# Offsetting the MoE loop's semaphore counts by one starting increment, and ordering the dense FFN's residual add by its own producer

A Trainium2 kernel in raw Bass, reviewed for correctness before it was run.

## The reference

~~~python
import math
import jax, jax.numpy as jnp
from jax import lax
import numpy as np
D_MODEL = 1024
BATCH = 1
SEQ = 256
DEPTH = 2
CHUNK = 64
GDN_HEADS = 4
GDN_DK = 128
GDN_DV = 128
CONV_K = 4
GDN_QK = GDN_HEADS * GDN_DK
GDN_V = GDN_HEADS * GDN_DV
CONV_CH = 2 * GDN_QK + GDN_V
SWA_Q_HEADS = 8
SWA_KV_HEADS = 2
SWA_HEAD_DIM = 64
SWA_Q = SWA_Q_HEADS * SWA_HEAD_DIM
SWA_KV = SWA_KV_HEADS * SWA_HEAD_DIM
WINDOW = 128
WINDOW_CHUNKS = WINDOW // CHUNK
ROT_DIM = SWA_HEAD_DIM // 4
ROPE_THETA = 500000.0
D_FF = 3584
N_EXPERTS = 8
TOP_K = 2
EPS = 1e-6
IN_SPLITS = (GDN_QK, GDN_QK, GDN_V, GDN_V, GDN_HEADS, GDN_HEADS,
             SWA_Q, SWA_KV, SWA_KV, D_MODEL, D_MODEL)
IN_WIDTH = sum(IN_SPLITS)
kernel_name = "hybrid_gdn_swa_moe_block"
def rmsnorm(x, w):
    x32 = x.astype(jnp.float32)
    y = x32 * lax.rsqrt(jnp.mean(x32 * x32, axis=-1, keepdims=True) + EPS)
    return (y * w.astype(jnp.float32)).astype(x.dtype)
def modulate(h, shift, scale):
    return h * (1.0 + scale[:, None, :]) + shift[:, None, :]
def l2norm(x):
    return x * lax.rsqrt(jnp.sum(x * x, axis=-1, keepdims=True) + EPS)
def causal_depthwise_conv(x, w):
    ch = x.shape[-1]
    return lax.conv_general_dilated(
        x, w[:, None, :].astype(x.dtype), window_strides=(1,), padding=[(CONV_K - 1, 0)],
        dimension_numbers=("NWC", "WIO", "NWC"), feature_group_count=ch)
def gated_delta_rule(q, k, v, g, beta):
    b_, seq, nh, dk = q.shape
    dv = v.shape[-1]
    n = seq // CHUNK
    to_c = lambda t: t.reshape(b_, n, CHUNK, nh, -1).transpose(0, 3, 1, 2, 4)
    q, k, v = to_c(q), to_c(k), to_c(v)
    g = g.reshape(b_, n, CHUNK, nh).transpose(0, 3, 1, 2)
    beta = beta.reshape(b_, n, CHUNK, nh).transpose(0, 3, 1, 2)
    g_cum = jnp.cumsum(g, axis=-1)
    idx = jnp.arange(CHUNK)
    incl = idx[:, None] >= idx[None, :]
    strict = idx[:, None] > idx[None, :]
    decay = jnp.exp(jnp.where(incl, g_cum[..., :, None] - g_cum[..., None, :], -jnp.inf))
    k_beta = k * beta[..., None]
    v_beta = v * beta[..., None]
    lmat = jnp.where(strict, jnp.einsum('bhncd,bhnsd->bhncs', k_beta, k) * decay, 0.0)
    eye = jnp.eye(CHUNK, dtype=q.dtype)
    t_mat = lax.linalg.triangular_solve(eye + lmat, jnp.broadcast_to(eye, lmat.shape),
                                        left_side=True, lower=True, unit_diagonal=True)
    u = jnp.einsum('bhncs,bhnse->bhnce', t_mat, v_beta)
    w = jnp.einsum('bhncs,bhnsd->bhncd', t_mat, k_beta * jnp.exp(g_cum)[..., None])
    attn_intra = jnp.where(incl, jnp.einsum('bhncd,bhnsd->bhncs', q, k) * decay, 0.0)
    g_last = g_cum[..., -1]
    k_to_end = k * jnp.exp(g_last[..., None] - g_cum)[..., None]
    q_decay = q * jnp.exp(g_cum)[..., None]
    mv = lambda t: jnp.moveaxis(t, 2, 0)
    xs = (mv(q_decay), mv(k_to_end), mv(u), mv(w), mv(attn_intra), mv(g_last))
    def step(state, inp):
        qd, kd, u_c, w_c, a_c, gl = inp
        v_new = u_c - jnp.einsum('bhcd,bhde->bhce', w_c, state)
        o = jnp.einsum('bhcd,bhde->bhce', qd, state) + jnp.einsum('bhcs,bhse->bhce', a_c, v_new)
        state = state * jnp.exp(gl)[..., None, None] + jnp.einsum('bhcd,bhce->bhde', kd, v_new)
        return state, o
    s0 = jnp.zeros((b_, nh, dk, dv), q.dtype)
    _, o = lax.scan(step, s0, xs)
    return o.transpose(1, 0, 3, 2, 4).reshape(b_, seq, nh, dv)
def partial_rope(x, positions):
    half = ROT_DIM // 2
    inv_freq = ROPE_THETA ** (-jnp.arange(0, ROT_DIM, 2, dtype=jnp.float32) / ROT_DIM)
    ang = positions.astype(jnp.float32)[..., None] * inv_freq
    cos = jnp.cos(ang)[:, :, None, :]
    sin = jnp.sin(ang)[:, :, None, :]
    xr = x[..., :ROT_DIM].astype(jnp.float32)
    x1, x2 = xr[..., :half], xr[..., half:]
    rot = jnp.concatenate([x1 * cos - x2 * sin, x2 * cos + x1 * sin], axis=-1)
    return jnp.concatenate([rot.astype(x.dtype), x[..., ROT_DIM:]], axis=-1)
def kv_band(t):
    b_, seq, hk, dh = t.shape
    n = seq // CHUNK
    tp = jnp.pad(t, ((0, 0), ((WINDOW_CHUNKS - 1) * CHUNK, 0), (0, 0), (0, 0)))
    parts = [tp[:, wi * CHUNK: wi * CHUNK + seq].reshape(b_, n, CHUNK, hk, dh)
             for wi in range(WINDOW_CHUNKS)]
    return jnp.concatenate(parts, axis=2)
def sliding_window_sink_attention(q, k, v, sinks):
    b_, seq, hq, dh = q.shape
    n = seq // CHUNK
    grp = SWA_Q_HEADS // SWA_KV_HEADS
    span = WINDOW_CHUNKS * CHUNK
    qc = q.reshape(b_, n, CHUNK, SWA_KV_HEADS, grp, dh)
    kb, vb = kv_band(k), kv_band(v)
    s = jnp.einsum('bnqhgd,bnkhd->bhgnqk', qc, kb).astype(jnp.float32) * (dh ** -0.5)
    kchunk = jnp.arange(n)[:, None] - (WINDOW_CHUNKS - 1) + jnp.arange(span)[None, :] // CHUNK
    s = jnp.where((kchunk >= 0)[:, None, :], s, -jnp.inf)
    sink = sinks.astype(jnp.float32).reshape(SWA_KV_HEADS, grp)[None, :, :, None, None]
    m = jnp.maximum(jnp.max(s, axis=-1), sink)
    p = jnp.exp(s - m[..., None])
    denom = jnp.sum(p, axis=-1) + jnp.exp(sink - m)
    p = (p / denom[..., None]).astype(v.dtype)
    o = jnp.einsum('bhgnqk,bnkhd->bnqhgd', p, vb)
    return o.reshape(b_, seq, hq, dh)
def token_mixer(h, positions, w_in, conv_w, a_log, dt_bias, gdn_norm_w, sinks,
                w_a_out, w_b_out, w_mix_out):
    b_, seq, _ = h.shape
    f32 = jnp.float32
    split_at = np.cumsum(IN_SPLITS)[:-1].tolist()
    (q_a, k_a, v_a, z_a, b_a, a_a, q_b, k_b, v_b, g_a, g_b) = jnp.split(h @ w_in, split_at, axis=-1)
    qkv = jax.nn.silu(causal_depthwise_conv(jnp.concatenate([q_a, k_a, v_a], axis=-1), conv_w))
    q_a, k_a, v_a = jnp.split(qkv, [GDN_QK, 2 * GDN_QK], axis=-1)
    q_a = l2norm(q_a.reshape(b_, seq, GDN_HEADS, GDN_DK).astype(f32)) * (GDN_DK ** -0.5)
    k_a = l2norm(k_a.reshape(b_, seq, GDN_HEADS, GDN_DK).astype(f32))
    v_a = v_a.reshape(b_, seq, GDN_HEADS, GDN_DV).astype(f32)
    beta = jax.nn.sigmoid(b_a.astype(f32))
    g = -jnp.exp(a_log.astype(f32)) * jax.nn.softplus(a_a.astype(f32) + dt_bias.astype(f32))
    o_a = gated_delta_rule(q_a, k_a, v_a, g, beta)
    o_a = rmsnorm(o_a, gdn_norm_w) * jax.nn.silu(z_a.reshape(b_, seq, GDN_HEADS, GDN_DV).astype(f32))
    o_a = o_a.reshape(b_, seq, GDN_V).astype(h.dtype)
    q_b = partial_rope(q_b.reshape(b_, seq, SWA_Q_HEADS, SWA_HEAD_DIM), positions)
    k_b = partial_rope(k_b.reshape(b_, seq, SWA_KV_HEADS, SWA_HEAD_DIM), positions)
    v_b = v_b.reshape(b_, seq, SWA_KV_HEADS, SWA_HEAD_DIM)
    o_b = sliding_window_sink_attention(q_b, k_b, v_b, sinks).reshape(b_, seq, SWA_Q)
    y = jax.nn.sigmoid(g_a) * (o_a @ w_a_out) + jax.nn.sigmoid(g_b) * (o_b @ w_b_out)
    return y @ w_mix_out
def swiglu(h, w_gate, w_up, w_down):
    return (jax.nn.silu(h @ w_gate) * (h @ w_up)) @ w_down
def moe_swiglu(h, router_w, router_b, w_gate, w_up, w_down):
    logits = (h @ router_w).astype(jnp.float32) + router_b.astype(jnp.float32)
    top_v, top_i = lax.top_k(logits, TOP_K)
    wts = jax.nn.softmax(top_v, axis=-1)
    combine = jnp.sum(jax.nn.one_hot(top_i, N_EXPERTS, dtype=jnp.float32) * wts[..., None], axis=-2)
    combine = combine.astype(h.dtype)
    out = jnp.zeros_like(h)
    for e in range(N_EXPERTS):
        out = out + combine[..., e:e + 1] * swiglu(h, w_gate[e], w_up[e], w_down[e])
    return out
def setup_inputs(seed: int = 0) -> dict:
    key = jax.random.key(seed)
    ks = iter(jax.random.split(key, 40))
    f32 = jnp.float32
    normal = lambda shape: jax.random.normal(next(ks), shape, f32)
    nrm = lambda shape, fan_in: normal(shape) * (fan_in ** -0.5)
    n_dense = (DEPTH + 1) // 2
    n_moe = DEPTH // 2
    x = normal((BATCH, SEQ, D_MODEL))
    c = normal((BATCH, D_MODEL))
    positions = (jax.random.randint(next(ks), (BATCH, 1), 0, 4096, dtype=jnp.int32)
                 + jnp.arange(SEQ, dtype=jnp.int32)[None, :])
    ada_w = nrm((DEPTH, D_MODEL, 6 * D_MODEL), D_MODEL)
    ada_b = 0.02 * normal((DEPTH, 6 * D_MODEL))
    norm_mix_w = 1.0 + 0.05 * normal((DEPTH, D_MODEL))
    norm_ffn_w = 1.0 + 0.05 * normal((DEPTH, D_MODEL))
    w_in = nrm((DEPTH, D_MODEL, IN_WIDTH), D_MODEL)
    conv_w = nrm((DEPTH, CONV_K, CONV_CH), CONV_K)
    a_log = jnp.log(jax.random.uniform(next(ks), (DEPTH, GDN_HEADS), f32, 1.0, 16.0))
    dt = jnp.exp(jax.random.uniform(next(ks), (DEPTH, GDN_HEADS), f32, math.log(1e-3), math.log(1e-1)))
    dt_bias = dt + jnp.log(-jnp.expm1(-dt))
    gdn_norm_w = 1.0 + 0.05 * normal((DEPTH, GDN_DV))
    sinks = 0.5 * normal((DEPTH, SWA_Q_HEADS))
    w_a_out = nrm((DEPTH, GDN_V, D_MODEL), GDN_V)
    w_b_out = nrm((DEPTH, SWA_Q, D_MODEL), SWA_Q)
    w_mix_out = nrm((DEPTH, D_MODEL, D_MODEL), D_MODEL)
    ffn_w_gate = nrm((n_dense, D_MODEL, D_FF), D_MODEL)
    ffn_w_up = nrm((n_dense, D_MODEL, D_FF), D_MODEL)
    ffn_w_down = nrm((n_dense, D_FF, D_MODEL), D_FF)
    router_w = nrm((n_moe, D_MODEL, N_EXPERTS), D_MODEL)
    router_b = 0.01 * normal((n_moe, N_EXPERTS))
    moe_w_gate = nrm((n_moe, N_EXPERTS, D_MODEL, D_FF), D_MODEL)
    moe_w_up = nrm((n_moe, N_EXPERTS, D_MODEL, D_FF), D_MODEL)
    moe_w_down = nrm((n_moe, N_EXPERTS, D_FF, D_MODEL), D_FF)
    final_norm_w = 1.0 + 0.05 * normal((D_MODEL,))
    return {"x": x, "c": c, "positions": positions, "ada_w": ada_w, "ada_b": ada_b,
            "norm_mix_w": norm_mix_w, "norm_ffn_w": norm_ffn_w, "w_in": w_in, "conv_w": conv_w,
            "a_log": a_log, "dt_bias": dt_bias, "gdn_norm_w": gdn_norm_w, "sinks": sinks,
            "w_a_out": w_a_out, "w_b_out": w_b_out, "w_mix_out": w_mix_out,
            "ffn_w_gate": ffn_w_gate, "ffn_w_up": ffn_w_up, "ffn_w_down": ffn_w_down,
            "router_w": router_w, "router_b": router_b, "moe_w_gate": moe_w_gate,
            "moe_w_up": moe_w_up, "moe_w_down": moe_w_down, "final_norm_w": final_norm_w}
def reference(x, c, positions, ada_w, ada_b, norm_mix_w, norm_ffn_w, w_in, conv_w, a_log,
              dt_bias, gdn_norm_w, sinks, w_a_out, w_b_out, w_mix_out, ffn_w_gate, ffn_w_up,
              ffn_w_down, router_w, router_b, moe_w_gate, moe_w_up, moe_w_down, final_norm_w):
    c_act = jax.nn.silu(c)
    for layer in range(DEPTH):
        ada = c_act @ ada_w[layer] + ada_b[layer]
        sh1, sc1, gt1, sh2, sc2, gt2 = jnp.split(ada, 6, axis=-1)
        h = modulate(rmsnorm(x, norm_mix_w[layer]), sh1, sc1)
        x = x + gt1[:, None, :] * token_mixer(
            h, positions, w_in[layer], conv_w[layer], a_log[layer], dt_bias[layer],
            gdn_norm_w[layer], sinks[layer], w_a_out[layer], w_b_out[layer], w_mix_out[layer])
        h = modulate(rmsnorm(x, norm_ffn_w[layer]), sh2, sc2)
        j = layer // 2
        if layer % 2 == 0:
            f = swiglu(h, ffn_w_gate[j], ffn_w_up[j], ffn_w_down[j])
        else:
            f = moe_swiglu(h, router_w[j], router_b[j], moe_w_gate[j], moe_w_up[j], moe_w_down[j])
        x = x + gt2[:, None, :] * f
    return rmsnorm(x, final_norm_w)
_drawn_inputs = setup_inputs
def setup_inputs(seed=0):
    import zlib
    import numpy as np
    out = dict(_drawn_inputs(seed))
    spreads = {}
    factors = {'sinks': 8.0, 'router_b': 4.231}
    for name, (base, spread) in spreads.items():
        noise = np.random.default_rng([zlib.crc32(name.encode()), seed]).standard_normal(out[name].shape)
        drawn = base * np.exp(spread * noise) if base else spread * noise
        out[name] = __import__('jax').numpy.asarray(drawn.astype(out[name].dtype))
    for name, factor in factors.items():
        out[name] = (out[name] * factor).astype(out[name].dtype)
    return out
~~~

## The kernel before

This version passed the check below.

Parts that the change does not touch are left out, as marked.

~~~python
import math
from contextlib import ExitStack
import numpy as np
import concourse.bass as bass
from concourse import mybir
F32 = mybir.dt.float32
F32R = mybir.dt.float32r
BF16 = mybir.dt.bfloat16
I32 = mybir.dt.int32
ALU = mybir.AluOpType
ACT = mybir.ActivationFunctionType
AX = mybir.AxisListType
P = 128
EPS = 1e-6
NEG = -1e30
CHUNK = 64
ROPE_THETA = 500000.0
def build_program(nc, x, c, positions, ada_w, ada_b, norm_mix_w, norm_ffn_w, w_in, conv_w, a_log,
                  dt_bias, gdn_norm_w, sinks, w_a_out, w_b_out, w_mix_out, ffn_w_gate, ffn_w_up,
                  ffn_w_down, router_w, router_b, moe_w_gate, moe_w_up, moe_w_down, final_norm_w, out):
    D = x.shape[2]
    T = x.shape[1]
    L = ada_w.shape[0]
    KO = D // P
    TB = T // P
    NCH = T // CHUNK
    H = a_log.shape[1]
    DK = P
    NQH = sinks.shape[1]
    DH = CHUNK
    G = 2
    J = NQH // G
    F = ffn_w_gate.shape[2]
    E = moe_w_gate.shape[1]
    FC = F // 512
    ROT = DH // 4
    HALF = ROT // 2
    C_SWA = 4 * H * DK + 2 * H
    C_GATE = C_SWA + NQH * DH + 2 * G * DH
    C_BA = 4 * H * DK
    CTAPS = conv_w.shape[1]
    assert (D, T, L, H, NQH, E) == (1024, 256, 2, 4, 8, 8) and F % 512 == 0
    PAD = CTAPS - 1
    RAWW = T + PAD
    RING = 6
    UW = 2048
# ... lines 47 to 81 left out
    MU = 6 * FC
    NS_PRE, NS_MOE = 2, 3
# ... lines 84 to 119 left out
    with ctx:
        def sb(name, shape, dt=F32, where=ctx):
            return where.enter_context(nc.sbuf_tensor(name, shape, dt))
        def sem(name):
            return ctx.enter_context(nc.semaphore(name))
        ps = [ctx.enter_context(nc.psum_tensor(f"bank{b}", [P, 512], F32)) for b in range(8)]
# ... lines 126 to 199 left out
        KB = wk(11008, H, T)
        EG = wk(12032, H, T)
        ED = wk(13056, H, T)
        g_rows = [wk(14080, TB, 512), wk(15104, TB, 512), wk(16128, TB, 512)]
        LT = wk(14080, TB * H, P)
        AT = wk(15104, TB * H, P)
        U = wk(16128, TB * H, P)
        X = wk(8192, TB * H, P)
        XT = wk(9216, TB * H, P)
# ... lines 209 to 213 left out
        OT = wk(8192, H, T)
# ... lines 215 to 383 left out
        SETUP_IN = 16 * (2 * L + 4)
        SETUP_B = 16 * (7 + TB)
# ... lines 386 to 389 left out
        COL_NM, COL_NF, COL_CONV = 0, L * KO, 2 * L * KO
        COL_AB, COL_C, COL_GN = P, P + L * 48, P + L * 48 + KO
        att_reader = ["a"] * 3 + ["d"] * 2 + ["a"] * 2 + ["d"] * 2 + ["d"] * 4 + ["a"] * 4 + ["d"] * 2
        T_SCORE, T_TURN, T_PV = (3, 9), (5, 13), (7, 17)
        NTASK = len(att_reader)
        NATT_A = att_reader.count("a")
        NATT_D = att_reader.count("d")
        def att_freed(eng, l, t):
            r = att_reader[t]
            n = att_reader[:t + 1].count(r) + l * (NATT_A if r == "a" else NATT_D)
            eng.wait_ge(att_a if r == "a" else att_d, n)
        block = ctx.enter_context(nc.Block())
        @block.sync
# ... lines 403 to 479 left out
        def _(pool):
# ... lines 481 to 495 left out
            for i in range(HALF):
                for k in range(2):
                    link(pool.memset(invf[:, k * HALF + i:k * HALF + i + 1],
                                     float(np.float32(ROPE_THETA) ** np.float32(-2.0 * i / ROT))))
            pool.tensor_copy(one_c[:], ones[:, 0:1]).then_inc(consts, 1)
            for m, base, cm, step in ((incl_blk, 0, -1, 1), (after_blk, -1, 1, -1), (before_blk, -1, -1, 1)):
                link(pool.memset(m[:], 1.0))
# ... lines 503 to 544 left out
        def _(act):
# ... lines 546 to 551 left out
            def hi(n, u_wait, ring_slot, buf, free):
                act.wait_ge(landed[ring_slot], u_wait)
                if free is not None:
                    act.wait_ge(split_used, free)
                act.copy(w_hi[buf][:], ring[:, ring_slot, :]).then_inc(hi_ready, 1)
            def ahead(key, by=1):
                upto = min(s_of[key] + by, S0 - 1)
# ... lines 559 to 566 left out
            def norm(m, tmp):
                for tb in range(TB):
                    act.activation(tmp[:, tb * 4:(tb + 1) * 4, :].rearrange("p a b -> p (a b)"), xs[:, tb, :],
                                   ACT.Square, accum_out=stat[:, tb:tb + 1]).then_inc(ssq, 1)
                act.wait_ge(ssq, 2 * m + 2)
                act.activation(stat[:, 2:4], stat[:, 0:2], ACT.Sqrt, bias=eps_c[:, 0:1],
                               scale=1.0 / D).then_inc(rstd_s, 1)
            def h_high(m, tmp):
                for kp in range(4):
                    act.wait_ge(hmod, 4 * m + kp + 1)
                    act.copy(hT_hi[:, 2 * kp:2 * kp + 2, :], tmp[:, 2 * kp:2 * kp + 2, :]).then_inc(h_hi_s, 1)
            act.wait_ge(cols_s, 1)
            act.activation(c_silu[:], cols[:, COL_C:COL_C + KO], ACT.Silu).then_inc(csil, 1)
            act.wait_ge(rope_pre, 1)
            act.activation(rope[:].rearrange("p t k e -> p (t k e)"), ang[:, 5, :], ACT.Sin).then_inc(rope_s, 1)
            act.copy(ba_hi[:].rearrange("p l k n -> p (l k n)"), ba_raw).then_inc(small_hi, 1)
            act.copy(rw_hi[:].rearrange("p k n -> p (k n)"), rw_raw).then_inc(small_hi, 1)
            for l in range(L):
                if l == 0:
# ... lines 586 to 600 left out
                for j in range(6):
                    product(("qkvz", l, j))
                    if j >= 2:
                        act.wait_ge(conv_s, 6 * l + j - 1)
                    act.copy(raw[j % 2][:, :, PAD:], ps[j % 2][:].rearrange("p (a b) -> p a b", a=2)).then_inc(raw_s, 1)
                    if j:
                        silu_of(j - 1)
# ... lines 608 to 617 left out
                for tb in range(TB):
                    act.copy(a_qk[:, tb, NQH:NQH + G, :],
                             ps[tb][:, 0:P].rearrange("p (g d) -> p g d", g=G)).then_inc(sw_s, 1)
                    act.copy(a_v[:, tb, :], ps[tb][:, P:2 * P]).then_inc(sw_s, 1)
                for j in range(4):
                    act.wait_ge(l2_ps, 4 * l + j + 1)
# ... lines 624 to 630 left out
                if l == 0:
                    act.activation(head_rows[:, 2 * L * H:3 * L * H], head_rows[:, 0:L * H], ACT.Exp)
                act.activation(gb[:, 4], gb[:, 4], ACT.Ln, bias=one_c[:, 0:1]).then_inc(beta_e, 1)
                def att(t):
                    act.wait_ge(att_ps, NTASK * l + t + 1)
# ... lines 636 to 639 left out
                att(2)
                act.copy(a_kT, ps[2][:, 0:T]).then_inc(att_a, 1)
                for tb in range(TB):
                    keys = P * (tb + 1)
# ... lines 644 to 676 left out
                for n in range(4):
                    act.wait_ge(tok_ps, 4 * l + n + 1)
                    dst = (v_tok, k_tok)[n // 2][:, n % 2]
                    act.copy(dst.rearrange("p h d -> p (h d)"), ps[2 + n][:]).then_inc(tok_s, 1)
                for j in range(5):
                    gate(j)
                for n in range(NCH):
# ... lines 684 to 686 left out
                    act.wait_ge(vn_ps, NCH * l + n + 1)
                    act.copy(v_new[rows].rearrange("p h d -> p (h d)"), ps[5][rows, :]).then_inc(vn_s, 1)
                    act.wait_ge(o_ps, NCH * l + n + 1)
                    act.copy(OT[:, :, n * CHUNK:(n + 1) * CHUNK],
                             ps[7][:, 0:H * CHUNK].rearrange("p (h c) -> p h c", h=H)).then_inc(o_s, 1)
                    if n < 3:
# ... lines 693 to 702 left out
                act.wait_ge(oaf, l + 1)
                act.copy(oa_hi[:], OT).then_inc(oa_h, 1)
                for cc in range(2):
                    ahead(("wb", l, cc), 1)
                    act.wait_ge(yb_s, 4 * l + 3 + cc)
                    act.copy(hT_hi[:, 4 * cc:4 * cc + 4, :], y_sum[:, 4 * cc:4 * cc + 4, :]).then_inc(y_hi_s, 1)
                ahead(("mix", l, 1, 1), 1)
                act.wait_ge(mix_s, 4 * (l + 1))
                if l == 0:
# ... lines 712 to 720 left out
                    def f_high(i):
                        if i >= 2:
                            ahead(("fd", i - 2), 1)
                            act.wait_ge(split_used, s_of[("fd", i - 2)] + 1)
                        act.wait_ge(fh_s, i + 1)
                        act.copy(f_hi[i % 2][:], f_h[:]).then_inc(fhh_s, 1)
                    for i in range(2 * FC):
                        f_silu(i)
                        ahead(("fu", i), 1)
                        f_high(i)
                    ahead(("qkvz", 1, 0), 0)
            act.wait_ge(mix_s, 4 * L)
            norm(3, e_tmp)
            h_high(3, e_tmp)
            act.wait_ge(lg_s, 1)
            act.activation(lg[:, 8, :, 0:1], lg[:, 8, :, 0:1], ACT.Exp).then_inc(lge_s, 1)
            act.wait_ge(ga_s, 2)
            act.copy(xg_hi[:], e_xf[:]).then_inc(xgh_s, 1)
            act.wait_ge(route_s, 1)
            n_items = act.value_load(meta[0:1, 0:1], min_val=E, max_val=E + 3)
            def copy_y(i):
                act.wait_ge(cb_ps, 4 * i)
                act.wait_ge(split_used, S0 + MU * i)
                for n in range(2):
                    act.copy(e_y[:, n * 512:(n + 1) * 512], ps[6 + n][:]).then_inc(y_c, 1)
            with act.Fori(0, n_items) as i:
                def split(p):
                    act.wait_ge(landed[p % RING],
                                16 * (MU // RING) * i + (level[p % RING] + 16 * (p // RING + 1)))
                    act.wait_ge(split_used, MU * i + (S0 + p - NS_MOE + 1))
                    act.copy(w_hi[p % NS_MOE][:], ring[:, p % RING, :]).then_inc(hi_ready, 1)
                split(0)
                split(1)
                copy_y(i)
                for p, (kind, fc, half) in enumerate(moe_units):
                    if p + 2 < MU:
                        split(p + 2)
                    if kind == "g" and half == 1:
                        act.wait_ge(split_used, MU * i + (S0 + p + 1))
                        act.wait_ge(mh_s, FC * i + max(fc - 1, 0))
                        act.activation(e_g[fc % 2][:], ps[2 * (fc % 2)][:], ACT.Silu).then_inc(ms_s, 1)
                    f = turned_after.get(p)
                    if f is not None:
                        act.wait_ge(mt_ps, FC * i + f + 1)
                        act.wait_ge(split_used, MU * i + (S0 + (mp[("d", f - 2, 1)] + 1 if f >= 2 else 0)))
                        act.copy(h_hi[f % 2][:].rearrange("p a b -> p (a b)"), ps[4][:]).then_inc(mhh_s, 1)
                    if (kind, fc, half) == ("d", FC - 2, 1):
                        act.wait_ge(ga_s, 2 * i + 4)
                        act.wait_ge(split_used, MU * i + (S0 + mp[("u", FC - 1, 1)] + 1))
                        act.copy(xg_hi[:], e_xf[:]).then_inc(xgh_s, 1)
            copy_y(n_items)
            act.wait_ge(xf_s, 2)
            norm(4, e_tmp)
        @block.tensor
        def _(pe):
            def by_token(o, xh, xl, wh, wl, start, stop):
                pe.matmul(o, xh, wh, start=start, stop=False)
                pe.matmul(o, xh, wl, start=False, stop=False)
                return pe.matmul(o, xl, wh, start=False, stop=stop)
            def by_channel(o, wh, wl, xh, xl, start, stop):
                pe.matmul(o, wh, xh, start=start, stop=False)
                pe.matmul(o, wh, xl, start=False, stop=False)
                return pe.matmul(o, wl, xh, start=False, stop=stop)
            def parts(key, k):
                pe.wait_ge(taken, u_of[key] + 1)
# ... lines 786 to 806 left out
            def gate_row(n, dg, banks):
                pe.wait_ge(gtd_s, n)
                for k in range(2):
                    ins = pe.matmul(ps[banks[k]][:], ones[:],
                                    dg[:, 4 * k:4 * k + 4, :].rearrange("p a b -> p (a b)"), start=True, stop=True)
                ins.then_inc(gt_ps, 1)
# ... lines 813 to 816 left out
            for l in range(L):
                if l == 1:
                    pe.wait_ge(fh_s, 2 * FC)
                    pe.wait_ge(xf_s, 1)
                else:
                    pe.wait_ge(cols_s, 1)
                acc = m_acc if l == 0 else f_acc
                for q in range(12):
                    pe.wait_ge(taken, u_of[("ada", l, q, 1)] + 1)
                    for t in range(4):
                        ins = pe.matmul(ps[0][:, 4 * q + t:4 * q + t + 1], acc[:, q, t * P:(t + 1) * P],
                                        ones[:, 0:1], start=True, stop=True)
                ins.then_inc(ada_ps, 1)
                turn_x(2 * l, m_xn)
# ... lines 831 to 837 left out
                def l2(j):
                    pe.wait_ge(sq_s, 4 * l + j + 1)
                    pe.matmul(ps[4 + j][:], ones[:], sq[j % 2], start=True, stop=True).then_inc(l2_ps, 1)
                pe.wait_ge(ada_s, l + 1)
                for j in range(8):
# ... lines 843 to 1014 left out
                for n in range(2):
                    ins = pe.matmul(ps[4 + n][:], ones[:], o_sq[:, 2 * n:2 * n + 2, :].rearrange("p a b -> p (a b)"),
                                    start=True, stop=True)
                ins.then_inc(on_ps, 1)
                pe.wait_ge(gate_s, 8 * (l + 1))
                for br, (xh, xl, ready) in enumerate(((oa_hi, oa_lo, oa_s), (ob_hi, ob_lo, att_d))):
                    pe.wait_ge(ready, (l + 1) * (NATT_D if br else 1))
                    for cc in range(2):
                        wh, wl = parts((("wa", "wb")[br], l, cc), 4)
# ... lines 1024 to 1044 left out
                if l == 0:
                    turn_x(1, f_xn)
                    pe.wait_ge(h_s, 8)
                    def f_down(i):
                        wh, wl = parts(("fd", i), 2)
                        pe.wait_ge(fhl_s, i + 1)
                        for tb in range(TB):
                            for hf in range(2):
                                for ft in range(2):
                                    cs = slice(hf * 512, (hf + 1) * 512)
                                    ins = by_token(ps[4 + 2 * tb + hf][:], f_hi[i % 2][:, ft, tokens(tb)],
                                                   f_lo[i % 2][:, ft, tokens(tb)], wh[:, ft, cs], wl[:, ft, cs],
                                                   i == 0 and ft == 0, i == 2 * FC - 1 and ft == 1)
                        ins.then_inc(split_used, 1)
                    for i in range(2 * FC):
                        if i >= 2:
                            pe.wait_ge(fs_s, i - 1)
# ... lines 1062 to 1065 left out
                        if i:
                            f_down(i - 1)
                    f_down(2 * FC - 1)
                    gate_row(2, f_dg, (0, 1))
            turn_x(3, e_xn)
            pe.wait_ge(h_s, 16)
            for tb in range(TB):
                for ko in range(KO):
                    ins = by_token(ps[2][:, E * tb:E * (tb + 1)], hT_hi[:, ko, tokens(tb)], hT_lo[:, ko, tokens(tb)],
                                   rw_hi[:, ko, :], rw_lo[:, ko, :], ko == 0, ko == KO - 1)
            ins.then_inc(logit_ps, 1)
            pe.wait_ge(upper_s, 1)
            pe.matmul(ps[3][:, 0:P], ones[:], upper[:], start=True, stop=True).then_inc(logit_ps, 1)
            pe.wait_ge(sel_s, 1)
            sel = [lg[:, 6, tb, :] for tb in range(TB)]
            pe.matmul(ps[5][:, 0:E], upper[:], sel[0], start=True, stop=True)
            pe.matmul(ps[5][:, E:2 * E], ones[:], sel[0], start=True, stop=False)
            pe.matmul(ps[5][:, E:2 * E], upper[:], sel[1], start=False, stop=True)
            pe.matmul(ps[5][:, 2 * E:3 * E], ones[:], sel[0], start=True, stop=False)
            pe.matmul(ps[5][:, 2 * E:3 * E], ones[:], sel[1], start=False, stop=True).then_inc(pos_ps, 1)
            pe.wait_ge(route_s, 1)
            n_items = pe.value_load(meta[0:1, 0:1], min_val=E, max_val=E + 3)
            def gather(piece, done):
                pe.wait_ge(ga_s, done)
                for k in range(4):
                    for tb in range(TB):
                        ko = 4 * piece + k
                        ins = pe.matmul(ps[5][:, k * P:(k + 1) * P], e_xn[:, tb, ko * P:(ko + 1) * P],
                                        e_p[:, tb, :], start=tb == 0, stop=tb == TB - 1)
                ins.then_inc(ga_ps, 1)
            def combine(i, k):
                tb, hf = divmod(k, 2)
                if k == 0:
                    pe.wait_ge(y_c, 2 * i + 2)
                    pe.wait_ge(pwt_s, i + 1)
                    pe.wait_ge(ga_s, 2 * i + 2)
                pe.wait_ge(cb_s, 4 * i + k)
                pe.matmul(ps[5][:], e_pwT[:, tokens(tb)], e_y[:, hf * 512:(hf + 1) * 512],
                          start=True, stop=True).then_inc(cb_ps, 1)
            pe.wait_ge(p_s, 1)
            gather(0, 0)
            gather(1, 1)
            with pe.Fori(0, n_items) as i:
                for p, (kind, fc, half) in enumerate(moe_units):
                    b = p % NS_MOE
                    pe.wait_ge(taken, MU * i + (U0 + p + 1))
                    if kind in "gu":
                        if p == 0:
                            pe.wait_ge(xg_s, i + 1)
                        if half == 0:
                            pe.wait_ge(ms_s if kind == "g" else mh_s, FC * i + max(fc - 1, 0))
                        wh, wl = (w[b][:].rearrange("p (k n) -> p k n", k=4) for w in (w_hi, w_lo))
                        bank = ps[2 * (fc % 2) + (kind == "u")]
                        for kk in range(4):
                            ko = 4 * half + kk
                            ins = by_token(bank[:], xg_hi[:, ko, :], xg_lo[:, ko, :], wh[:, kk, :], wl[:, kk, :],
                                           ko == 0, ko == KO - 1)
                    else:
                        if half == 0:
                            pe.wait_ge(mhl_s, FC * i + (fc + 1))
                            if fc == 0:
                                pe.wait_ge(y_c, 2 * i + 2)
                        wh, wl = (w[b][:].rearrange("p (k n) -> p k n", k=2) for w in (w_hi, w_lo))
                        for hf in range(2):
                            for ft in range(2):
                                f = 2 * half + ft
                                cs = slice(hf * 512, (hf + 1) * 512)
                                ins = by_token(ps[6 + hf][:], h_hi[fc % 2][:, f, :], h_lo[fc % 2][:, f, :],
                                               wh[:, ft, cs], wl[:, ft, cs], fc == 0 and f == 0,
                                               fc == FC - 1 and f == 3)
                    ins.then_inc(split_used, 1)
                    if p < 4:
                        combine(i, p)
                    f = turned_after.get(p)
                    if f is not None:
                        pe.wait_ge(mh_s, FC * i + (f + 1))
                        pe.wait_ge(mhl_s, FC * i + f)
                        for k in range(4):
                            ins = pe.transpose(ps[4][:, k * P:(k + 1) * P], e_h[f % 2][:, k * P:(k + 1) * P], ident[:])
                        ins.then_inc(mt_ps, 1)
                    if p == mp[("g", 2, 0)]:
                        pe.wait_ge(pw_s, i + 1)
                        pe.wait_ge(cb_s, 4 * i + 4)
                        for tb in range(TB):
                            ins = pe.transpose(ps[5][:, tb * P:(tb + 1) * P], e_pw[:, tb, :], ident[:])
                        ins.then_inc(pwt_ps, 1)
                    if p == mp[("g", 4, 0)]:
                        pe.wait_ge(p_s, i + 2)
                        pe.wait_ge(pwt_s, i + 2)
                        gather(0, 2 * i + 2)
                    if p == mp[("g", 4, 1)]:
                        gather(1, 2 * i + 3)
            for k in range(4):
                combine(n_items, k)
            gate_row(4, e_dg, (0, 1))
        @block.vector
        def _(dve):
            n_chain = [0]
            def mark(ins):
                n_chain[0] += 1
                ins.then_inc(dve_c, 1)
                return n_chain[0]
            def link(ins):
                dve.wait_ge(dve_c, mark(ins))
            def f32(t):
                return t.bitcast(F32)
# ... lines 1172 to 1174 left out
            def take(u):
# ... lines 1176 to 1182 left out
                l, q, kh = key[1:]
                acc = (m_acc if l == 0 else f_acc)[:, q, :]
                dve.wait_ge(landed[u % RING], landed_at[u])
                dve.wait_ge(taken, u)
                w = ring[:, u % RING, :].rearrange("p (k n) -> p k n", k=4)
                for kk in range(4):
                    ck = c_silu[:, 4 * kh + kk:4 * kh + kk + 1]
                    if kh == 0 and kk == 0:
                        ins = dve.tensor_scalar(acc, w[:, kk, :], ck, None, ALU.mult)
                    else:
                        ins = dve.scalar_tensor_tensor(acc, w[:, kk, :], ck, acc, ALU.mult, ALU.add)
                    if kk < 3:
                        link(ins)
                    else:
                        ins.then_inc(taken, 1)
            def take_upto(u):
# ... lines 1199 to 1206 left out
            def norm(m, xn):
                l, which = divmod(m, 2)
                w_at = (COL_NF if which else COL_NM) + l * KO
                link(dve.scalar_tensor_tensor(wsc[:], adac[:, l, (1 + 3 * which) * KO:(2 + 3 * which) * KO], 1.0,
                                              cols[:, w_at:w_at + KO], ALU.add, ALU.mult))
                dve.wait_ge(rstd_s, m + 1)
                link(dve.reciprocal(stat[:, 4:6], stat[:, 2:4]))
                for tb in range(TB):
                    dve.tensor_scalar(xn[:, tb, :], xs[:, tb, :], stat[:, 4 + tb:5 + tb], None,
# ... lines 1216 to 1261 left out
            dve.tensor_scalar(ang[:, 5, :], ang[:, 0, :], 3.1415925, -3.1415925, ALU.min,
                              ALU.max).then_inc(rope_pre, 1)
            dve.wait_ge(small_hi, 2)
            dve.tensor_tensor(ba_lo[:].rearrange("p l k n -> p (l k n)"), ba_raw,
# ... lines 1266 to 1270 left out
            for l in range(L):
# ... lines 1272 to 1284 left out
                link(dve.tensor_tensor(gb[:, 2], ba[:, :, H:2 * H],
                                       wide(head_rows[:, (L + l) * H:(L + l + 1) * H], [P, TB, H], 1), ALU.add))
                dve.scalar_tensor_tensor(gb[:, 3], gb[:, 2], -1.0, gb[:, 2], ALU.mult, ALU.max).then_inc(beta_a, 1)
                for j in range(6):
                    ahead(("qkvz", l, j), 1)
# ... lines 1290 to 1293 left out
                    for tap in range(CTAPS):
                        for t in range(2):
# ... lines 1296 to 1299 left out
                            else:
                                dve.wait_ge(dve_c, at[t])
                                ins = dve.scalar_tensor_tensor(cv[j % 2][:, t, :], src, cols[:, cc:cc + 1],
                                                               cv[j % 2][:, t, :], ALU.mult, ALU.add)
# ... lines 1304 to 1399 left out
                for n in range(NCH):
# ... lines 1401 to 1407 left out
                    if n < NCH - 1:
                        ahead(("gate", l, 5 + n), 0)
                        dve.wait_ge(su_ps, 3 * l + n + 1)
                        if n == 0:
                            dve.tensor_copy(state.rearrange("p h d -> p (h d)"), ps[6][:]).then_inc(st_s, 1)
                        else:
                            dve.wait_ge(st_s, 3 * l + n)
                            for h in range(H):
# ... lines 1416 to 1426 left out
                for br in range(2):
                    for cc in range(2):
                        product((("wa", "wb")[br], l, cc), 1)
                        for n in range(2):
                            got = ps[4 * br + 2 * cc + n][:].rearrange("p (a b) -> p a b", a=2)
                            gate = gate_sb[:, 8 * br + 4 * cc + 2 * n:8 * br + 4 * cc + 2 * n + 2, :]
                            to = (y_tmp[:, 2 * n:2 * n + 2, :] if br
                                  else y_sum[:, 4 * cc + 2 * n:4 * cc + 2 * n + 2, :])
                            ins = dve.tensor_tensor(to, got, gate, ALU.mult)
                        if br:
# ... lines 1437 to 1449 left out
                for cc in range(2):
                    product(("mix", l, cc, 1), 1)
                    cs = slice(cc * 512, (cc + 1) * 512)
                    for tb in range(TB):
                        ins = dve.tensor_tensor(m_xt[:, tb, :], ps[2 * cc + tb][:], m_gt[:, cs], ALU.mult)
                    link(ins)
                    for tb in range(TB):
                        dve.tensor_tensor(xs[:, tb, cs], xs[:, tb, cs], m_xt[:, tb, :], ALU.add).then_inc(mix_s, 1)
                dve.wait_ge(mix_s, 4 * (l + 1))
                if l == 0:
                    norm(1, f_xn)
                    modulate(1, f_tmp)
                    for i in range(2 * FC):
                        ahead(("fg", i), 1)
                        dve.wait_ge(fs_s, i + 1)
                        product(("fu", i), 1)
                        if i:
                            dve.wait_ge(fhh_s, i)
                        dve.tensor_tensor(f_h[:].rearrange("p a b -> p (a b)"), f_g[i % 2][:].rearrange("p a b -> p (a b)"),
                                          ps[2 * (i % 2) + 1][:], ALU.mult).then_inc(fh_s, 1)
                        dve.wait_ge(fhh_s, i + 1)
                        dve.tensor_tensor(f_lo[i % 2][:], f_h[:], f32(f_hi[i % 2][:]), ALU.subtract).then_inc(fhl_s, 1)
                    gate_diag(2, 0, 5, f_dg[:])
                    product(("fd", 2 * FC - 1), 1)
                    gate_copy(2, f_gt, (0, 1))
                    for tb in range(TB):
                        for hf in range(2):
                            cs = slice(hf * 512, (hf + 1) * 512)
                            dve.tensor_tensor(f_xn[:, tb, cs], ps[4 + 2 * tb + hf][:], f_gt[:, cs], ALU.mult)
                        ins = mark(dve.memset(f_dg[:, 0, 0:1], 0.0))
                        dve.wait_ge(dve_c, ins)
                        ins = dve.tensor_tensor(xs[:, tb, :], xs[:, tb, :], f_xn[:, tb, :], ALU.add)
                        if tb == TB - 1:
                            ins.then_inc(xf_s, 1)
                    dve.wait_ge(xf_s, 1)
            norm(3, e_xn)
            modulate(3, e_tmp)
            by_tok = [P, TB, E]
            dve.wait_ge(logit_ps, 1)
            link(dve.tensor_tensor(lg[:, 0], ps[2][:, 0:TB * E].rearrange("p (t e) -> p t e", t=TB),
                                   wide(rb_row[:], by_tok, 1), ALU.add))
            dve.wait_ge(logit_ps, 2)
            link(dve.tensor_copy(slots[:], ps[3][:, 0:P]))
            link(dve.tensor_scalar(rsm[:, 0, :], slots[:, 0:E], -1.0, float(E), ALU.mult, ALU.add))
            def first_max(src, top, dst):
                link(dve.tensor_reduce(top, src, AX.X, ALU.max))
                link(dve.tensor_tensor(lg[:, 1], src, top.to_broadcast(by_tok), ALU.is_equal))
                link(dve.tensor_tensor(lg[:, 1], lg[:, 1], wide(rsm[:, 0, :], by_tok, 1), ALU.mult))
                link(dve.tensor_reduce(lg[:, 10, :, 0:1], lg[:, 1], AX.X, ALU.max))
                link(dve.tensor_tensor(dst, lg[:, 1], lg[:, 10, :, 0:1].to_broadcast(by_tok), ALU.is_equal))
            top1, top2 = lg[:, 5, :, 0:1], lg[:, 11, :, 0:1]
# ... lines 1501 to 1548 left out
                                            ALU.is_equal, ALU.mult)
                ins.then_inc(pw_s, 1)
            def gathered(piece, n):
                dve.wait_ge(ga_ps, n)
                for k in range(4):
                    ko = 4 * piece + k
                    ins = dve.tensor_scalar(e_xf[:, ko, :], ps[5][:, k * P:(k + 1) * P], wsc[:, ko:ko + 1],
                                            adac[:, 1, 3 * KO + ko:3 * KO + ko + 1], ALU.mult, ALU.add)
                ins.then_inc(ga_s, 1)
            def gathered_low(n):
                dve.wait_ge(xgh_s, n)
                dve.tensor_tensor(xg_lo[:], e_xf[:], f32(xg_hi[:]), ALU.subtract).then_inc(xg_s, 1)
            def combined(i, k):
                tb, hf = divmod(k, 2)
                cs = slice(hf * 512, (hf + 1) * 512)
                dve.wait_ge(cb_ps, 4 * i + (k + 1))
                dve.tensor_tensor(e_acc[:, tb, cs], e_acc[:, tb, cs], ps[5][:], ALU.add).then_inc(cb_s, 1)
            perm(0, 1)
            gathered(0, 1)
            gathered(1, 2)
            gathered_low(1)
            dve.wait_ge(route_s, 1)
            n_items = dve.value_load(meta[0:1, 0:1], min_val=E, max_val=E + 3)
            with dve.Fori(0, n_items) as i:
                def low(p):
                    dve.wait_ge(hi_ready, MU * i + (S0 + p + 1))
                    dve.tensor_tensor(w_lo[p % NS_MOE][:], ring[:, p % RING, :], f32(w_hi[p % NS_MOE][:]),
                                      ALU.subtract).then_inc(taken, 1)
                low(0)
                low(1)
                for p, (kind, fc, half) in enumerate(moe_units):
                    if p + 2 < MU:
                        low(p + 2)
                    if p < 4:
                        combined(i, p)
                    if p == mp[("g", 1, 0)]:
                        weighted_perm(i, 2 * i + 2)
                    if p == mp[("g", 3, 0)]:
                        dve.wait_ge(ga_ps, 2 * i + 2)
                        perm(i + 1, 2 * i + 3)
                    if kind == "u" and half == 1:
                        dve.wait_ge(ms_s, FC * i + (fc + 1))
                        dve.wait_ge(split_used, MU * i + (S0 + p + 1))
                        dve.wait_ge(mt_ps, FC * i + max(fc - 1, 0))
                        dve.tensor_tensor(e_h[fc % 2][:], e_g[fc % 2][:], ps[2 * (fc % 2) + 1][:],
                                          ALU.mult).then_inc(mh_s, 1)
                    f = turned_after.get(p)
                    if f is not None:
                        dve.wait_ge(mhh_s, FC * i + (f + 1))
                        dve.tensor_tensor(h_lo[f % 2][:].rearrange("p a b -> p (a b)"), ps[4][:],
                                          f32(h_hi[f % 2][:]).rearrange("p a b -> p (a b)"),
                                          ALU.subtract).then_inc(mhl_s, 1)
                    if p == mp[("g", 2, 0)]:
                        dve.wait_ge(pwt_ps, i + 1)
                        dve.tensor_copy(e_pwT[:], ps[5][:, 0:T]).then_inc(pwt_s, 1)
                    if p == mp[("g", 4, 0)]:
                        gathered(0, 2 * i + 3)
                    if p == mp[("g", 4, 1)]:
                        gathered(1, 2 * i + 4)
                    if (kind, fc, half) == ("d", FC - 2, 1):
                        gathered_low(i + 2)
            for k in range(4):
                combined(n_items, k)
            gate_diag(4, 1, 5, e_dg[:])
            gate_copy(4, e_gt, (0, 1))
            dve.wait_ge(cb_s, 4 * n_items + 4)
            link(dve.tensor_tensor(e_acc[:], e_acc[:], wide(e_gt[:], [P, TB, D], 1), ALU.mult))
            dve.tensor_tensor(xs[:], xs[:], e_acc[:], ALU.add).then_inc(xf_s, 1)
            dve.wait_ge(xf_s, 2)
            dve.wait_ge(rstd_s, 5)
            link(dve.reciprocal(stat[:, 4:6], stat[:, 2:4]))
            dve.wait_ge(fin_s, 16)
            for tb in range(TB):
                ins = dve.scalar_tensor_tensor(e_acc[:, tb, :], xs[:, tb, :], stat[:, 4 + tb:5 + tb], fw_row[:],
                                               ALU.mult, ALU.mult)
            ins.then_inc(out_s, 1)
INPUTS = ["x", "c", "positions", "ada_w", "ada_b", "norm_mix_w", "norm_ffn_w", "w_in", "conv_w", "a_log",
          "dt_bias", "gdn_norm_w", "sinks", "w_a_out", "w_b_out", "w_mix_out", "ffn_w_gate", "ffn_w_up",
          "ffn_w_down", "router_w", "router_b", "moe_w_gate", "moe_w_up", "moe_w_down", "final_norm_w"]
def kernel(**inputs):
    import concourse.bacc as bacc
    from concourse.bass_utils import run_bass_kernel_spmd
    nc = bacc.Bacc("TRN2", target_bir_lowering=False, num_devices=1)
    arrays, args = {}, []
    for name in INPUTS:
        a = np.ascontiguousarray(inputs[name])
        arrays[f"in_{name}_dram"] = a
        args.append(nc.dram_tensor(f"in_{name}_dram", a.shape, mybir.dt.from_np(a.dtype),
                                   kind="ExternalInput").ap())
    shape = tuple(inputs["x"].shape)
    args.append(nc.dram_tensor("out_dram", shape, F32, kind="ExternalOutput").ap())
# ... lines 1640 to 1643 left out
~~~

## The change

In the expert loop, six semaphores (`ms_s`, `mh_s`, `mhl_s`, `mt_ps`, `cb_ps`, `cb_s`) were waited on with register-computed values that could be zero on the first trip. The change gives each of them one increment before the loop, from the engine that increments it inside the loop, and raises every wait on it by one. First-trip waits then have a positive target and the same ordering as before. In the dense FFN epilogue, a dummy memset used as a completion marker is replaced by a link on the second multiply itself.

~~~diff
--- before.py
+++ after.py
@@ -735,12 +735,13 @@
             act.wait_ge(lg_s, 1)
             act.activation(lg[:, 8, :, 0:1], lg[:, 8, :, 0:1], ACT.Exp).then_inc(lge_s, 1)
             act.wait_ge(ga_s, 2)
             act.copy(xg_hi[:], e_xf[:]).then_inc(xgh_s, 1)
+            act.copy(stat[:, 9:10], one_c[:]).then_inc(ms_s, 1)
             act.wait_ge(route_s, 1)
             n_items = act.value_load(meta[0:1, 0:1], min_val=E, max_val=E + 3)
             def copy_y(i):
-                act.wait_ge(cb_ps, 4 * i)
+                act.wait_ge(cb_ps, 4 * i + 1)
                 act.wait_ge(split_used, S0 + MU * i)
                 for n in range(2):
                     act.copy(e_y[:, n * 512:(n + 1) * 512], ps[6 + n][:]).then_inc(y_c, 1)
             with act.Fori(0, n_items) as i:
@@ -756,13 +757,13 @@
                     if p + 2 < MU:
                         split(p + 2)
                     if kind == "g" and half == 1:
                         act.wait_ge(split_used, MU * i + (S0 + p + 1))
-                        act.wait_ge(mh_s, FC * i + max(fc - 1, 0))
+                        act.wait_ge(mh_s, FC * i + max(fc, 1))
                         act.activation(e_g[fc % 2][:], ps[2 * (fc % 2)][:], ACT.Silu).then_inc(ms_s, 1)
                     f = turned_after.get(p)
                     if f is not None:
-                        act.wait_ge(mt_ps, FC * i + f + 1)
+                        act.wait_ge(mt_ps, FC * i + (f + 2))
                         act.wait_ge(split_used, MU * i + (S0 + (mp[("d", f - 2, 1)] + 1 if f >= 2 else 0)))
                         act.copy(h_hi[f % 2][:].rearrange("p a b -> p (a b)"), ps[4][:]).then_inc(mhh_s, 1)
                     if (kind, fc, half) == ("d", FC - 2, 1):
                         act.wait_ge(ga_s, 2 * i + 4)
@@ -1077,10 +1078,10 @@
             pe.wait_ge(upper_s, 1)
             pe.matmul(ps[3][:, 0:P], ones[:], upper[:], start=True, stop=True).then_inc(logit_ps, 1)
             pe.wait_ge(sel_s, 1)
             sel = [lg[:, 6, tb, :] for tb in range(TB)]
-            pe.matmul(ps[5][:, 0:E], upper[:], sel[0], start=True, stop=True)
-            pe.matmul(ps[5][:, E:2 * E], ones[:], sel[0], start=True, stop=False)
+            pe.matmul(ps[5][:, 0:E], upper[:], sel[0], start=True, stop=True).then_inc(mt_ps, 1)
+            pe.matmul(ps[5][:, E:2 * E], ones[:], sel[0], start=True, stop=False).then_inc(cb_ps, 1)
             pe.matmul(ps[5][:, E:2 * E], upper[:], sel[1], start=False, stop=True)
             pe.matmul(ps[5][:, 2 * E:3 * E], ones[:], sel[0], start=True, stop=False)
             pe.matmul(ps[5][:, 2 * E:3 * E], ones[:], sel[1], start=False, stop=True).then_inc(pos_ps, 1)
             pe.wait_ge(route_s, 1)
@@ -1098,9 +1099,9 @@
                 if k == 0:
                     pe.wait_ge(y_c, 2 * i + 2)
                     pe.wait_ge(pwt_s, i + 1)
                     pe.wait_ge(ga_s, 2 * i + 2)
-                pe.wait_ge(cb_s, 4 * i + k)
+                pe.wait_ge(cb_s, 4 * i + (k + 1))
                 pe.matmul(ps[5][:], e_pwT[:, tokens(tb)], e_y[:, hf * 512:(hf + 1) * 512],
                           start=True, stop=True).then_inc(cb_ps, 1)
             pe.wait_ge(p_s, 1)
             gather(0, 0)
@@ -1112,18 +1113,18 @@
                     if kind in "gu":
                         if p == 0:
                             pe.wait_ge(xg_s, i + 1)
                         if half == 0:
-                            pe.wait_ge(ms_s if kind == "g" else mh_s, FC * i + max(fc - 1, 0))
+                            pe.wait_ge(ms_s if kind == "g" else mh_s, FC * i + max(fc, 1))
                         wh, wl = (w[b][:].rearrange("p (k n) -> p k n", k=4) for w in (w_hi, w_lo))
                         bank = ps[2 * (fc % 2) + (kind == "u")]
                         for kk in range(4):
                             ko = 4 * half + kk
                             ins = by_token(bank[:], xg_hi[:, ko, :], xg_lo[:, ko, :], wh[:, kk, :], wl[:, kk, :],
                                            ko == 0, ko == KO - 1)
                     else:
                         if half == 0:
-                            pe.wait_ge(mhl_s, FC * i + (fc + 1))
+                            pe.wait_ge(mhl_s, FC * i + (fc + 2))
                             if fc == 0:
                                 pe.wait_ge(y_c, 2 * i + 2)
                         wh, wl = (w[b][:].rearrange("p (k n) -> p k n", k=2) for w in (w_hi, w_lo))
                         for hf in range(2):
@@ -1137,16 +1138,16 @@
                     if p < 4:
                         combine(i, p)
                     f = turned_after.get(p)
                     if f is not None:
-                        pe.wait_ge(mh_s, FC * i + (f + 1))
-                        pe.wait_ge(mhl_s, FC * i + f)
+                        pe.wait_ge(mh_s, FC * i + (f + 2))
+                        pe.wait_ge(mhl_s, FC * i + (f + 1))
                         for k in range(4):
                             ins = pe.transpose(ps[4][:, k * P:(k + 1) * P], e_h[f % 2][:, k * P:(k + 1) * P], ident[:])
                         ins.then_inc(mt_ps, 1)
                     if p == mp[("g", 2, 0)]:
                         pe.wait_ge(pw_s, i + 1)
-                        pe.wait_ge(cb_s, 4 * i + 4)
+                        pe.wait_ge(cb_s, 4 * i + 5)
                         for tb in range(TB):
                             ins = pe.transpose(ps[5][:, tb * P:(tb + 1) * P], e_pw[:, tb, :], ident[:])
                         ins.then_inc(pwt_ps, 1)
                     if p == mp[("g", 4, 0)]:
@@ -1474,11 +1475,11 @@
                     gate_copy(2, f_gt, (0, 1))
                     for tb in range(TB):
                         for hf in range(2):
                             cs = slice(hf * 512, (hf + 1) * 512)
-                            dve.tensor_tensor(f_xn[:, tb, cs], ps[4 + 2 * tb + hf][:], f_gt[:, cs], ALU.mult)
-                        ins = mark(dve.memset(f_dg[:, 0, 0:1], 0.0))
-                        dve.wait_ge(dve_c, ins)
+                            ins = dve.tensor_tensor(f_xn[:, tb, cs], ps[4 + 2 * tb + hf][:], f_gt[:, cs], ALU.mult)
+                            if hf == 1:
+                                link(ins)
                         ins = dve.tensor_tensor(xs[:, tb, :], xs[:, tb, :], f_xn[:, tb, :], ALU.add)
                         if tb == TB - 1:
                             ins.then_inc(xf_s, 1)
                     dve.wait_ge(xf_s, 1)
@@ -1560,10 +1561,12 @@
                 dve.tensor_tensor(xg_lo[:], e_xf[:], f32(xg_hi[:]), ALU.subtract).then_inc(xg_s, 1)
             def combined(i, k):
                 tb, hf = divmod(k, 2)
                 cs = slice(hf * 512, (hf + 1) * 512)
-                dve.wait_ge(cb_ps, 4 * i + (k + 1))
+                dve.wait_ge(cb_ps, 4 * i + (k + 2))
                 dve.tensor_tensor(e_acc[:, tb, cs], e_acc[:, tb, cs], ps[5][:], ALU.add).then_inc(cb_s, 1)
+            for started in (mh_s, mhl_s, cb_s):
+                dve.memset(stat[:, 8:9], 0.0).then_inc(started, 1)
             perm(0, 1)
             gathered(0, 1)
             gathered(1, 2)
             gathered_low(1)
@@ -1586,11 +1589,11 @@
                     if p == mp[("g", 3, 0)]:
                         dve.wait_ge(ga_ps, 2 * i + 2)
                         perm(i + 1, 2 * i + 3)
                     if kind == "u" and half == 1:
-                        dve.wait_ge(ms_s, FC * i + (fc + 1))
+                        dve.wait_ge(ms_s, FC * i + (fc + 2))
                         dve.wait_ge(split_used, MU * i + (S0 + p + 1))
-                        dve.wait_ge(mt_ps, FC * i + max(fc - 1, 0))
+                        dve.wait_ge(mt_ps, FC * i + max(fc, 1))
                         dve.tensor_tensor(e_h[fc % 2][:], e_g[fc % 2][:], ps[2 * (fc % 2) + 1][:],
                                           ALU.mult).then_inc(mh_s, 1)
                     f = turned_after.get(p)
                     if f is not None:
@@ -1610,9 +1613,9 @@
             for k in range(4):
                 combined(n_items, k)
             gate_diag(4, 1, 5, e_dg[:])
             gate_copy(4, e_gt, (0, 1))
-            dve.wait_ge(cb_s, 4 * n_items + 4)
+            dve.wait_ge(cb_s, 4 * n_items + 5)
             link(dve.tensor_tensor(e_acc[:], e_acc[:], wide(e_gt[:], [P, TB, D], 1), ALU.mult))
             dve.tensor_tensor(xs[:], xs[:], e_acc[:], ALU.add).then_inc(xf_s, 1)
             dve.wait_ge(xf_s, 2)
             dve.wait_ge(rstd_s, 5)
~~~

## The check

The check is the build for the chip, then a run in the instruction-level simulator with its race detector on. The run must end, and the outputs must be finite and agree with the reference within bounds. The ways it can end:

A. it passes
B. a data race: two accesses to the same memory (SBUF, PSUM or DRAM) that nothing orders, a PSUM bank conflict among them
C. a semaphore race: a wait that different increments can meet, or an increment or clear that is not ordered with a wait and can change what the wait sees
D. deadlock or hang: instructions wait on each other for ever, whether the build finds the cycle, the simulator stops, or the run times out
E. NaN or inf turns up in an output or on the way
F. wrong values: finite, but they differ from the reference by more than the check allows
G. a read of memory that was never written or still holds another tile's data, or an access out of bounds
H. the build refuses the kernel: no space, an operand or instruction that the hardware rules do not allow, or a check of the builder such as low-precision accumulation
I. the chip stops the program with an error

## The review, before the run

The main risk is a count that moved on one side only, so each semaphore is traced with FC = 7.

**`ms_s`**
- ACT alone increments it: once at `act.copy(stat[:, 9:10], one_c[:])`, then once per Silu.
- The PE "g" wait goes from `max(fc - 1, 0)` to `max(fc, 1)`. The values 0, 0, 1, 2 become 1, 1, 2, 3, each old plus one.
- DVE waits for `fc + 2`. Trip 1, fc = 0 needs 9, which is 1 + 7 + 1.

**`mh_s`**
- DVE alone increments it: one memset, then one per `e_h`.
- The ACT Silu wait and the PE "u" wait use `max(fc, 1)`. The PE transpose wait uses `f + 2`. All are old plus one.

**`mhl_s`**
- DVE alone increments it. The PE down-projection waits for `fc + 2` and the transpose for `f + 1`. Both are shifted.

**`mt_ps`**
- PE alone increments it: the first `ps[5]` routing matmul, then one per transpose group.
- ACT waits for `f + 2` and DVE for `max(fc, 1)`. Both are shifted.

**`cb_ps`**
- PE alone increments it: one start, then four per trip.
- `copy_y` waits for `4 * i + 1` and `combined` for `4 * i + (k + 2)`. The tail `copy_y(n_items)` needs 4n + 1, exactly what the loop leaves.

**`cb_s`**
- DVE alone increments it. `combine` waits for `4 * i + (k + 1)`, the `e_pw` transpose for `4 * i + 5`, and the end for `4 * n_items + 5`. The total is 1 + 4(n + 1) = 4n + 5.

Each semaphore has one incrementing engine, and its start comes earlier in that engine's program. No loop increment can stand in for the start, so the shifted waits admit the same states as the old ones. `mhh_s`, `y_c`, `xg_s`, `pwt_s` and `split_used` have no new increments and unchanged waits.

**First-trip deadlock**
- PE's starts follow `sel_s` and precede the route wait.
- ACT's start needs only `ga_s` at 2, which the pre-loop `gathered` calls supply.
- DVE's three starts come before `perm(0, 1)`.
- `copy_y(0)` needs `cb_ps` ≥ 1 and has it. `combine(0, 0)` needs `cb_s` ≥ 1 and `y_c` ≥ 2. `combined(0, 0)` then needs `cb_ps` ≥ 2. There is no cycle.

**PSUM reuse**
- Banks 0–3 stay guarded by `ms_s`/`mh_s`, bank 4 by `mt_ps`/`mhl_s`, bank 5 by `cb_ps`/`cb_s` and banks 6–7 by `y_c`. All keep their effective thresholds.

**FFN epilogue**
- `link(ins)` follows the `hf == 1` multiply, before the add that reads both halves of `f_xn`. The `hf == 0` multiply is earlier in the same queue.
- The mix epilogue already links only the last of two writes. The old dummy memset relied on the same in-order completion. `n_chain` still advances once per `tb`.

**Scratch columns**
- The visible code uses `stat` columns 0–5, so columns 8 and 9 do not collide there. The declaration is hidden and must have at least ten columns.
- `one_c` is [P, 1], and ACT already used it as a bias.

**Least trust**
- The loop `dve.memset(stat[:, 8:9], 0.0).then_inc(started, 1)` writes one column three times with no wait between.
- This is write-after-write on one in-order engine, with the same value and no reader. The same-engine hazard the Trainium skill's VectorE page measures is a read after a write. PE accumulation already rewrites addresses in program order without waits. A detector that wants every same-engine overlap ordered would object here.
- Hidden helpers such as `perm` could also wait on a shifted semaphore, though their visible dependencies give no reason to.

Numerics are unchanged: the dummy values are never read.

Chances: A 82%, B 8%, C 2%, D 2%, E 0.5%, F 1%, G 2%, H 2%, I 0.5%.

Forecast: A

## The result

The version failed with a data race.

~~~text
RaceCondition: Single-core race (core 0)
WRITE(stat) without proper synchronization with prior op WRITE(stat) which is DVE instruction #812, but this WRITE is only synchronized with DVE instructions through #810.
Prior Instruction I-10012 : DVE Memset out=[dt.float32@stat_set+8:[[16, 128], [1, 1]]] mode=Const constant=0  update:S[expert_hidden]++1
Current Instruction I-10013 : DVE Memset out=[dt.float32@stat_set+8:[[16, 128], [1, 1]]] mode=Const constant=0  update:S[expert_hidden_lo]++1
~~~

## The repair

A later version passed the same check. Against the failing version:

~~~diff
--- before.py
+++ after.py
@@ -1558,20 +1558,20 @@
                 ins.then_inc(ga_s, 1)
             def gathered_low(n):
                 dve.wait_ge(xgh_s, n)
                 dve.tensor_tensor(xg_lo[:], e_xf[:], f32(xg_hi[:]), ALU.subtract).then_inc(xg_s, 1)
             def combined(i, k):
                 tb, hf = divmod(k, 2)
                 cs = slice(hf * 512, (hf + 1) * 512)
                 dve.wait_ge(cb_ps, 4 * i + (k + 2))
                 dve.tensor_tensor(e_acc[:, tb, cs], e_acc[:, tb, cs], ps[5][:], ALU.add).then_inc(cb_s, 1)
-            for started in (mh_s, mhl_s, cb_s):
-                dve.memset(stat[:, 8:9], 0.0).then_inc(started, 1)
+            for n, started in enumerate((mh_s, mhl_s, cb_s)):
+                dve.memset(stat[:, 10 + n:11 + n], 0.0).then_inc(started, 1)
             perm(0, 1)
             gathered(0, 1)
             gathered(1, 2)
             gathered_low(1)
             dve.wait_ge(route_s, 1)
             n_items = dve.value_load(meta[0:1, 0:1], min_val=E, max_val=E + 3)
             with dve.Fori(0, n_items) as i:
                 def low(p):
                     dve.wait_ge(hi_ready, MU * i + (S0 + p + 1))
~~~

## Why

The fault is in the added start loop on the Vector engine:

`for started in (mh_s, mhl_s, cb_s):`
`dve.memset(stat[:, 8:9], 0.0).then_inc(started, 1)`

It issues three memsets to the same column of `stat`. Each increments a different semaphore, and the Vector engine waits on none of them before the next memset. They follow one another in one queue, but nothing tells the detector that one write has completed before the next begins.

The message names exactly this pair. Both instructions are DVE memsets with output `stat_set+8`, one element in each of 128 partitions. I-10012 updates `expert_hidden` and I-10013 updates `expert_hidden_lo`. The semaphore declarations are left out, but the names fit the first two entries of the tuple, `mh_s` and `mhl_s`, so these are the loop's first and second trips. The prior write is DVE instruction #812, while the later one is synchronized only through #810. The last wait that tells the Vector engine about its own progress therefore lies before the loop. The third memset, for `cb_s`, overlaps both earlier ones in the same way, but the message names only the first pair.

The detector's rule can be read from this. Issue order on one Vector queue does not count as synchronization; a wait that proves completion does. The kernel provides such a wait through `link`, which marks the instruction on `dve_c` and executes `dve.wait_ge(dve_c, mark(ins))`. The new loop spends each memset's increment on a loop semaphore and links none of them.

The repair changes the loop to `for n, started in enumerate((mh_s, mhl_s, cb_s)):` and the target to `stat[:, 10 + n:11 + n]`. The memsets now write columns 10, 11 and 12. No two overlap, so no order between them is needed. The address pattern in the message steps 16 elements per partition, so these columns lie inside the row, and they avoid column 9, which ACT's dummy copy writes.

Within the detector's terms this is a cure. The conflicting accesses are gone, and the increments, their engine and their place before `perm(0, 1)` are unchanged. Both changed lines belong to it, since `enumerate` supplies the column number. Linking each memset to its own semaphore, for example with `dve.wait_ge(started, 1)` inside the loop, should also order the writes; this was not run.

Nothing else in the change was altered for the passing version. That version passed with the raised waits, the starts on ACT and PE and the `link(ins)` in the dense FFN epilogue as they stood, so none of them made the check fail.

The evidence does not settle which instruction #811 is, nor how the detector treats write-after-read overlaps on one engine. Accumulating TensorE writes to one PSUM address were accepted: `by_token` issues three with no wait between them in the versions that passed. For Vector writes the message shows one case: this overlapping pair, with no wait between them, is refused.

## On a chip

Probably only the checker objects: all three memsets write the same 0.0, no printed line reads that column, and each increment belongs to its own memset, so the order of the writes cannot change a value. This rests on the code; the VectorE page of the Trainium skill measures stale same-engine reads after writes, and nothing shown measures two overlapping writes on a chip.

## The review in hindsight

The review found the right line and even the right mechanism under "Least trust", then chose A and gave B only 8%. The step that went wrong is "This is write-after-write on one in-order engine, with the same value and no reader." That rests on issue order and on the overlap being harmless, and the detector accepted neither as synchronization between the two writes. The review also leaned on "PE accumulation already rewrites addresses in program order without waits", which is a different engine and says nothing of how Vector writes are judged.

The printed code hinted the other way. The lines the change removed, `ins = mark(dve.memset(f_dg[:, 0, 0:1], 0.0))` and `dve.wait_ge(dve_c, ins)`, wrote one dummy column twice and waited after each write. `link(pool.memset(m[:], 1.0))` likewise gives a plain memset its own wait. The first wait also ordered the add that followed it, and the second is on the Pool engine, so they hint at the rule and do not prove it. The new loop has no such line, and the review closed the suspicion by analogy.

The semaphore arithmetic held: the later version passed with all the counts unchanged.

## What to carry to other kernels

When instructions are added only for their semaphore increments, check their dummy outputs as real accesses: give each its own address that nothing else uses, or wait for the earlier write's completion before the next one. Program order on the Vector queue did not satisfy the race detector for two overlapping writes, even with the same value and no reader. Keep "harmless" apart from "ordered", because a race detector tests the second.
